# A change to a kernel

A Trainium2 kernel in raw Bass. Each change is traced through the code before it is run; then its result is given, and at the end why.

## The inputs

From the reference program:

~~~python
D_MODEL = 1024
BATCH = 1
SEQ = 1024
DEPTH = 2
DEC_BATCH = 8
DEC_SEQ = 1
PAST_LEN = 2048
PAGE_SIZE = 128
N_MIXERS = 2
N_ATTN_LAYERS = (DEPTH + 1) // 2
N_CONV_LAYERS = DEPTH // 2
N_HEADS = 16
HEAD_DIM = D_MODEL // N_HEADS
CONV_WIDTH = 3
D_FF = -(-8 * D_MODEL // (3 * 256)) * 256
Q_BLOCK = 128
RMS_EPS = 1e-6
FORGET_BIAS_INIT = 3.0
NEG_INF = -1e30
kernel_name = "fox_shortconv_hybrid_step"
_drawn_inputs = setup_inputs
def setup_inputs(seed: int = 0) -> dict:
    key = jax.random.key(seed)
    ks = jax.random.split(key, 24)
    n_pages = PAST_LEN // PAGE_SIZE
    n_used = DEC_BATCH * n_pages
    n_pool = n_used + (n_used + 3) // 4
    f32 = jnp.float32
    nrm = lambda k, shape, scale: jax.random.normal(k, shape, f32) * scale
    page_table = jax.random.permutation(ks[6], n_pool)[:n_used].reshape(DEC_BATCH, n_pages).astype(jnp.int32)
    return {
        "x_prompt": nrm(ks[0], (BATCH, SEQ, D_MODEL), 1.0),
        "x_sample": nrm(ks[1], (DEC_BATCH, DEC_SEQ, D_MODEL), 1.0),
        "cache_k": nrm(ks[2], (N_ATTN_LAYERS, n_pool, PAGE_SIZE, N_HEADS, HEAD_DIM), 1.0),
        "cache_v": nrm(ks[3], (N_ATTN_LAYERS, n_pool, PAGE_SIZE, N_HEADS, HEAD_DIM), 1.0),
        "cache_logf": jax.nn.log_sigmoid(FORGET_BIAS_INIT + nrm(ks[4], (N_ATTN_LAYERS, n_pool, PAGE_SIZE, N_HEADS), 1.0)),
        "state_conv": nrm(ks[5], (N_CONV_LAYERS, DEC_BATCH, CONV_WIDTH - 1, D_MODEL), 1.0),
        "page_table": page_table,
        "norm_mix": 1.0 + nrm(ks[7], (DEPTH, D_MODEL), 0.02),
        "norm_ffn": 1.0 + nrm(ks[8], (DEPTH, D_MODEL), 0.02),
        "w_ffn_in": nrm(ks[9], (DEPTH, D_MODEL, 2 * D_FF), D_MODEL ** -0.5),
        "w_ffn_out": nrm(ks[10], (DEPTH, D_FF, D_MODEL), D_FF ** -0.5),
        "norm_final": 1.0 + nrm(ks[11], (D_MODEL,), 0.02),
        "attn_w_qkvf": nrm(ks[12], (N_ATTN_LAYERS, D_MODEL, 3 * D_MODEL + N_HEADS), D_MODEL ** -0.5),
        "attn_b_f": FORGET_BIAS_INIT + nrm(ks[13], (N_ATTN_LAYERS, N_HEADS), 0.1),
        "attn_w_o": nrm(ks[14], (N_ATTN_LAYERS, D_MODEL, D_MODEL), D_MODEL ** -0.5),
        "conv_w_in": nrm(ks[15], (N_CONV_LAYERS, D_MODEL, 3 * D_MODEL), D_MODEL ** -0.5),
        "conv_kernel": nrm(ks[16], (N_CONV_LAYERS, CONV_WIDTH, D_MODEL), CONV_WIDTH ** -0.5),
        "conv_w_out": nrm(ks[17], (N_CONV_LAYERS, D_MODEL, D_MODEL), D_MODEL ** -0.5),
    }
def setup_inputs(seed=0):
    import zlib
    import numpy as np
    out = dict(_drawn_inputs(seed))
    spreads = {}
    factors = {}
    for name, (base, spread) in spreads.items():
        noise = np.random.default_rng([zlib.crc32(name.encode()), seed]).standard_normal(out[name].shape)
        drawn = base * np.exp(spread * noise) if base else spread * noise
        out[name] = __import__('jax').numpy.asarray(drawn.astype(out[name].dtype))
    for name, factor in factors.items():
        out[name] = (out[name] * factor).astype(out[name].dtype)
    return out
~~~

## The kernel

This version passes the check below. Parts that the changes do not touch are left out, as marked.

~~~python
from contextlib import ExitStack, contextmanager
import concourse.bass as bass
from concourse import mybir
F32 = mybir.dt.float32
F32R = mybir.dt.float32r
BF16 = mybir.dt.bfloat16
I32 = mybir.dt.int32
ALU = mybir.AluOpType
ACT = mybir.ActivationFunctionType
X_AXIS = mybir.AxisListType.X
P = 128
NEG_INF = -1e30
# ... lines 13 to 37 left out
):
    _, S, D = x_prompt.shape
    NSEQ = x_sample.shape[0]
    _, POOL, PAGE, H, DH = cache_k.shape
# ... lines 42 to 44 left out
    KT = D // P
    TT = S // P
    NB = 3
    TB = T // NB
    BANK = 512
# ... lines 50 to 81 left out
    k_pages = cache_k.rearrange("l g p h d -> (l g) p (h d)")
    v_pages = cache_v.rearrange("l g p h d -> (l g) p (h d)")
# ... lines 84 to 95 left out
    def w_tile(w, row, kts, col):
        return w[row:row + kts * P, bass.ds(col, P)].rearrange("(k p) c -> p k c", p=P)
    ctx = ExitStack()
    with ctx:
# ... lines 100 to 103 left out
        PS = ctx.enter_context(nc.psum_tensor("PS", [P, 8 * BANK], F32))
# ... lines 105 to 123 left out
            a_f32 = sb("a_f32", [P, 2 * KT * T - 2 * T], F32, alias)
# ... lines 125 to 129 left out
        a_all = sb("a_all", [P, 2 * KT * T], F32R)
# ... lines 131 to 385 left out
        sa2 = sem("sa2")
        sa3 = sem("sa3")
        sa4 = sem("sa4")
        sa5 = sem("sa5")
        sa6 = sem("sa6")
        sa7 = sem("sa7")
        sa8 = sem("sa8")
        so1 = sem("so1")
        so2 = sem("so2")
        sa9 = sem("sa9")
        oin = [sem(f"oin{s}") for s in range(4)]
        oas = sem("oas")
        bhi = sem("bhi")
        blo = sem("blo")
        xin = sem("xin")
        sil = sem("sil")
        prd = sem("prd")
        cvt = sem("cvt")
        cvp = sem("cvp")
        cvc = sem("cvc")
        g_in = sem("g_in")
        row_mm = sem("row_mm")
        row_sq = sem("row_sq")
        row_bi = sem("row_bi")
        row_rt = sem("row_rt")
        row_dn = sem("row_dn")
        outs = sem("outs")
        NORMS = dict(mix0=0, mix1=1, ffn0=2, ffn1=3, final=4)
        TAP = 5
        PREV = 8
        S_OUT, S_SUM, S_MAX, S_SPREAD = 0, 256, 272, 400
        HQ = H // 4
        def w_slot(n):
            return (n + 1) % 2
        def w_count(n):
            return n // 2 + (2 if n % 2 else 1)
        def unit_cols(n):
            t, c = UNITS[n]
            return c * BANK, min(BANK, P * (t + 1) - c * BANK)
        def turned(part, h, k, future):
            if not future:
                at = P + (2 * part + h) * BANK + 256 * k
                return pt[:, at:at + 256]
            last = 4 * (2 * part + h + 1)
            return pt[:, 0:(last + 1) * P].rearrange("p (b c) -> p b c", c=P)[:, 0:last + 1:last, :]
        def probs(h, t):
            return probs_w[h][{7: 0, 3: 0, 6: 1, 2: 1, 5: 2, 4: 3, 1: 4, 0: 5}[t]]
        LAST = NPAIR - 1
        RAW1 = [KT, KT + HID + 1 + 3 * KT // 2 + KT]
        MM = [[w_count(3 * NPAIR - 1 - s) + KT + l * (4 * (HID - 1) + 3 * KT // 2 + KT) for s in range(2)] for l in range(2)]
        B_TILES = [KT + 1, KT + 1 + HID + 1 + KT]
        def phase(i, n):
            return (NSLOT * i + n - BASE) // PACE, (NSLOT * i + n - BASE) % PACE
        def ctr(*sems):
            return [Count(s) for s in sems]
        block = ctx.enter_context(nc.Block())
        @block.sync
        def _(sp):
            def load_x(c):
                sp.dma_start(xtok[:, :, 2 * P * c:2 * P * (c + 1)], x_tok[:, :, 2 * P * c:2 * P * (c + 1)])\
                  .then_inc(x_c[c], 16)
            for c in range(KT // 2):
                load_x(c)
            sp.dma_start(page_col[:, :], page_table.rearrange("b (g o) -> (b g) o", o=1)).then_inc(misc_in, 16)
            sp.dma_start(bf_bc[:, :], attn_b_f[0:1, :].to_broadcast([P, H])).then_inc(misc_in, 16)
            sp.dma_start(pages_sb[:, :], page_table.rearrange("b (o g) -> o (b g)", o=1)).then_inc(misc_in, 16)
            wl = [Count(w_lod[s]) for s in range(2)]
            def load_w(s, src, kts=KT, cols=P, first=False):
                if not first:
                    sp.wait_ge(w_lod[s], wl[s].up())
                sp.dma_start(raw[s][:, 0:kts, 0:cols], src).then_inc(w_raw[s], 16)
            def load_q(n):
                if n > 0:
                    sp.wait_ge(w_lod[w_slot(n - 1)], w_count(n - 1))
                sp.dma_start(raw[0][:, :, :], w_tile(w_qkvf, 0, KT, n % 3 * D + n // 3 * P)).then_inc(w_raw[0], 16)
            def load_p(m):
                if m >= VSLOT:
                    sp.wait_ge(vfr, m - VSLOT + 1)
                sp.dma_start(vpage[:, m % VSLOT, :], w_qkvf[m % KT * P:(m % KT + 1) * P, m // KT * D:(m // KT + 1) * D])\
                  .then_inc(vin[m % VSLOT], 16)
# ... lines 466 to 479 stand in the diff
                    sp.wait_ge(kml, NPG * b)
                sp.dma_start(q_bc[:, :], q_spill[b:b + 1, :].to_broadcast([P, D])).then_inc(qbi, 16)
            load_q(0)
            sp.wait_ge(rsm, 1)
            sp.wait_ge(hst, 1)
            load_p(0)
            sp.wait_ge(vec_t, 1)
            load_p(1)
            load_p(2)
            for m in range(VSLOT, KT):
                load_p(m)
            sp.wait_ge(xsd, 1)
            sp.dma_start(x_spill.rearrange("k p t -> p k t")[:, :, S:T], xsr[:, :, :]).then_inc(xss, 16)
            load_q(1)
            for m in range(KT, KT + VSLOT):
                load_p(m)
            sp.wait_ge(misc_in, 48)
            sp.wait_ge(ftr, KT)
            sp.wait_ge(sqr, 8)
            for g in range(KSLOT):
                load_k(g)
            sp.wait_ge(q4d[0], 1)
            for j in range(4):
                sp.dma_start(q_spill[:, 256 * j:256 * (j + 1)], qkv4[0][32 * j:32 * j + NSEQ, :]).then_inc(qsp, 16)
            sp.wait_ge(qsp, 64)
            load_query(0)
            load_q(2)
            for m in range(KT + VSLOT, 2 * KT):
                load_p(m)
            load_q(3)
            for m in range(2 * KT, 2 * KT + VSLOT):
                load_p(m)
            for g in range(KSLOT, KSLOT + 3):
                load_k(g)
            sp.wait_ge(ltd, 1)
            sp.dma_start(logf_prompt.rearrange("l o (t p) h -> p (l o t) h", p=P),
                         lt[:, 0:TT * H].rearrange("p (t h) -> p t h", h=H)).then_inc(out0, 16)
            sp.dma_start(logf_sample.rearrange("l b o h -> (l b o) h"), lt[0:NSEQ, TT * H:(TT + 1) * H]).then_inc(out0, 16)
            load_q(4)
            for g in range(KSLOT + 3, KSLOT + FRONT_KEYS):
                load_k(g)
            def store_sample(r, dst):
                sp.wait_ge(q4d[r], 1)
                for j in range(4):
                    sp.dma_start(dst[:, 256 * j:256 * (j + 1)], qkv4[r][32 * j:32 * j + NSEQ, :]).then_inc(out0, 16)
            def pair(i):
                for n in range(NSLOT):
                    if n == 4 and i < LAST:
                        load_q(3 * i + 5)
                    if n == 8 and i < LAST - 1:
                        load_q(3 * i + 6)
                    if n == 0 and 0 < i < LAST:
                        load_q(3 * i + 4)
                    if i == LAST and n == 0:
                        wl[0].value = w_count(3 * NPAIR - 1) - 1
                        load_w(0, w_tile(w_o, 0, 2, 0), 2)
                    if i == LAST and n == 3:
                        sp.wait_ge(mm[w_slot(3 * NPAIR - 1)], w_count(3 * NPAIR - 1))
                        sp.wait_ge(half, 3 * NPAIR)
                        for s in range(2):
                            sp.wait_ge(osp[s], 16 * 2 * 4)
                        for s in range(3):
                            sp.wait_ge(xsp[s], 16 * len(range(s, KT, 3)))
                        sp.wait_ge(xss, 16)
                    if i == LAST and 3 <= n <= 4:
                        for m in range(2 * n - 6, 2 * n - 4):
                            sp.dma_start(o_st[m][:, 0:S], o_spill[m, :, :]).then_inc(oin[m], 16)
                    if i == LAST and 3 <= n <= 6:
                        for m in range(2 * n - 6, 2 * n - 4):
                            sp.dma_start(x_old[:, m, :], x_spill[m, :, :]).then_inc(xin, 16)
                    if i == LAST and n == 10:
                        sp.wait_ge(ktd, 16 * NPAIR)
                        sp.wait_ge(vtd, 16 * NPAIR)
                        wl[1].value = w_count(3 * NPAIR - 2) - 1
                        load_w(1, w_tile(w_o, 0, 2, P), 2)
                    slot = NSLOT * i + n
                    b, r = phase(i, n)
                    if r == PACE - 1 and 1 <= b + 2 < NSEQ:
                        load_query(b + 2)
                    for g in range(NPAGES - KSLOT):
# ... lines 560 to 585 left out
            def ffn_loads(l):
# ... lines 587 to 591 left out
                def outer(j, s):
                    src = w_out[l][j * P:(j + 1) * P, :].rearrange("p (m c) -> p m c", c=P)
                    sp.dma_start(raw[s][:, :, :], src).then_inc(w_raw[s], 16)
# ... lines 595 to 637 left out
        def _(gp):
# ... lines 639 to 680 left out
            gp.indirect_dma_start(out=lf[:, :], out_offset=None, in_=logf_pages,
                                  in_offset=bass.IndirectOffsetOnAxis(ap=page_col[:, 0:1], axis=0)).then_inc(lf_in, 16)
# ... lines 683 to 775 left out
            for m in range(2):
                gp.wait_ge(bhi, m + 1)
                gp.tensor_tensor(bt(0, m)[1][:, 0:S], o_st[m][:, 0:S], bt(0, m)[0][:, 0:S].bitcast(F32), ALU.subtract)\
                  .then_inc(blo, 1)
# ... lines 780 to 783 left out
            def first_lows(l):
# ... lines 785 to 795 left out
                gp.wait_ge(blo, B_TILES[l])
# ... lines 797 to 842 left out
            def inner_low(j):
                gp.wait_ge(bhi, hi_c.up())
                gp.tensor_tensor(fb_lo[:, j % 2, :], f1, fb_hi[:, j % 2, :].bitcast(F32), ALU.subtract).then_inc(blo, 1)
# ... lines 846 to 882 left out
        def _(act):
# ... lines 884 to 909 left out
            def normed(m, x, norm, square_to):
                act.activation(a_hi[:, m, :] if isinstance(m, int) else
                               a_hi[:, bass.ds(m, 1), :].rearrange("p a t -> p (a t)"),
                               x, ACT.Copy, scale=vecs[:, m, NORMS[norm]:NORMS[norm] + 1] if isinstance(m, int) else
                               vecs[:, bass.ds(m, 1), NORMS[norm]:NORMS[norm] + 1].rearrange("p a o -> p (a o)"))\
# ... lines 915 to 1028 left out
            def output_halves(i, jj):
# ... lines 1030 to 1032 left out
                for h in range(2):
                    src = (P - DH, P) if h == 0 else (0, DH)
                    act.activation(o_tmp[h * DH:(h + 1) * DH, :], PS[src[0]:src[1], 6 * BANK + 256 * h:6 * BANK + 256 * (h + 1)],
# ... lines 1036 to 1113 left out
                sample(3)
                exponentials(i, 4)
                normalise(i, 6)
                sample(4)
                if not more:
                    high(0, 2)
                if i == 0:
                    sample_new()
                exponentials(i, 5)
                if i == 0:
                    act.activation(pt[:, 0:P], zeros[:, :], ACT.Copy).then_inc(ptz, 1)
                high_turned(i, 0)
                total(i, 5)
                sample(5)
                exponentials(i, 6)
                high_turned(i, 1)
                normalise(i, 5)
                store_values(i)
                sample(6)
                if more:
                    high_q(3 * i + 5)
                else:
                    early_tile(0)
                exponentials(i, 7)
                high_turned(i, 2)
                total(i, 4)
                sample(7)
                exponentials(i, 8)
                high_turned(i, 3)
                normalise(i, 4)
                sample(8)
                if not more:
                    early_tile(1)
                exponentials(i, 9)
                output_halves(i, 3)
                high_turned(i, 4)
                normalise(i, 3)
                sample(9)
                exponentials(i, 10)
                store_output(i, 3)
                high_turned(i, 5)
                normalise(i, 2)
                sample(10)
                exponentials(i, 11)
                high_turned(i, 6)
                normalise(i, 1)
                sample(11)
                if more:
                    high_keys(i + 1)
                output_halves(i, 2)
                high_turned(i, 7)
                if more:
                    high_query(i + 1)
                normalise(i, 0)
                if more:
                    select(i + 1)
                else:
                    high(1, 2)
                if i < LAST - 1:
                    high_q(3 * i + 6)
                sample(12)
                store_output(i, 2)
                high_turned(i, 8)
                sample(13)
                output_halves(i, 1)
                high_turned(i, 9)
                sample(14)
            wr[0].value = 16 * (3 * NPAIR)
            done[0].value, done[1].value = w_count(3 * NPAIR - 1) - 1, w_count(3 * NPAIR - 2) - 1
            for i in range(NPAIR):
                pair(i)
            store_output(LAST, 1)
            output_halves(LAST, 0)
            store_output(LAST, 0)
            act.wait_ge(sa9, NSEQ)
            act.activation(b01[0][:, 0:2, S:T], o_smp[:, 0:2, :], ACT.Copy).then_inc(bhi, 1)
            act.wait_ge(oas, 1)
            for m in range(2, KT + 2):
                if m >= 4:
                    high(m % 2, 2)
                if m < KT:
                    act.wait_ge(oin[m % 4], 16 * (m // 4 + 1))
                    if m == 7:
                        act.wait_ge(blo, 4)
                    act.activation(bt(0, m)[0], o_st[m][:, 0:T], ACT.Copy).then_inc(bhi, 1)
            def final_rows():
                for u in range(TT + 1):
                    n = NSEQ if ROWS[u] == TT else P
                    for side, ss in enumerate((ss_a, ss_b)):
                        act.wait_ge(row_mm, 2 * u + side + 1)
                        act.activation(sq_junk[0:n, side * BANK:(side + 1) * BANK], row_bank(u, side), ACT.Square,
                                       accum_out=row_col(ss, u)).then_inc(row_sq, 1)
                    act.wait_ge(row_bi, u + 1)
                    act.wait_ge(row_sq, 2 * u + 2)
                    act.activation(row_col(r_col, u), row_col(ss_b, u), ACT.Sqrt, bias=row_col(r_bias, u), scale=1.0 / D)\
                       .then_inc(row_rt, 1)
            def w_highs(l, j):
                jj = HID * l + j
                order, sums_ = (FIRST_HI, FIRST_SUMS) if j == 0 else (STEADY, STEADY_SUMS)
                sat = {c: n + 1 for n, c in enumerate(sums_)}
                for c in order:
                    if c == 0:
                        act.wait_ge(w_raw[0], wr[0].value + 16 * max(1, 2 * j))
                    if c == 6:
                        act.wait_ge(w_raw[1], wr[1].value + 16 * (j + 1))
                    if c in sat:
                        act.wait_ge(wss, 4 * jj + sat[c])
                    if j > 0:
                        act.wait_ge(mms, 7 * (jj - 1) + c + 1)
                    x = {0: raw[0][:, 0:HK, :], 4: raw[0][:, HK:KT, :], 6: raw[1][:, HK:KT, :]}[c] if c in (0, 4, 6) \
                        else W(j, c)[2]
                    act.activation(W(j, c)[0], x, ACT.Copy).then_inc(whs, 1)
                    yield c
            def halves(i, norm):
                m, s = MSEQ[i], i % 2
                act.wait_ge(ev[s], evc[s].up())
                at = 1 if m < HK else 5
                act.activation(c_f32[:, m % HK, at:at + 2, :], x_res[:, m, :].rearrange("p (h n) -> p h n", h=2), ACT.Copy,
                               scale=vecs[:, m, NORMS[norm]:NORMS[norm] + 1]).then_inc(ahi, 1)
                squares_free()
                squares(x_res[:, m, :], f1)
            ctc = Count(ctd)
            def high_sums(i):
                m = MSEQ[i]
                act.wait_ge(ctd, ctc.up())
                c = slice(0, 2) if m < HK else slice(2, 7)
                act.activation(c_hi[:, m % HK, c, :], c_f32[:, m % HK, c, :], ACT.Copy).then_inc(chi, 1)
            def sums_pass(l, norm):
                w = w_highs(l, 0)
                for i in range(KT):
                    if i >= KT - 2:
                        next(w)
                    if i == 2 and l == 1:
                        act.wait_ge(outs, 32)
                    halves(i, norm)
                    if i + 2 < KT:
                        high(i % 2, 6)
                    if i == KT - 1:
                        next(w)
                        next(w)
                        next(w)
                    high_sums(i)
                roots(RS_FIRST)
                for _ in w:
                    pass
            pr = Count(prd)
            def inner_high(j):
                act.wait_ge(prd, pr.up())
                act.activation(fb_hi[:, j % 2, :], f1, ACT.Copy).then_inc(bhi, 1)
            def gate_silu(jj):
                act.wait_ge(iv, 8 * jj + 7)
                act.activation(f0, f0, ACT.Silu).then_inc(sil, 1)
            def ffn_highs(l, norm):
                for j in range(HID):
                    jj = HID * l + j
                    if j > 0:
                        act.wait_ge(w_raw[0], wr[0].value + 16 * (2 * (j - 1) + 3))
                        for s in range(2):
                            act.wait_ge(mm[s], done[s].value + 1 + 4 * (j - 1))
                        act.activation(w_hi[0][:, :, :], raw[0][:, :, :], ACT.Copy).then_inc(w_hid[0], 1)
                        inner_high(j - 1)
                    act.wait_ge(mms, 7 * jj + 1)
                    act.activation(two(f0[:, 0:HN]), pairbank(0), ACT.Copy).then_inc(iu, 1)
                    if j < HID - 1:
                        for c in w_highs(l, j + 1):
                            if c == 5:
                                gate_silu(jj)
# ... lines 1281 to 1344 left out
        def _(pe):
# ... lines 1346 to 1528 left out
            def transposes(src, n):
                for t in range(4):
                    ins = pe.transpose(bank(4 + n, t * P, (t + 1) * P), src[:, (4 * n + t) * P:(4 * n + t + 1) * P],
# ... lines 1532 to 1657 left out
            bl = Count(blo)
# ... lines 1659 to 1670 left out
            pe.wait_ge(blo, 2)
# ... lines 1672 to 1675 left out
            def out_pass(l, n, ready, first=0):
                for i in range(first, KT):
# ... lines 1678 to 1680 left out
                    for q, m in enumerate(PASS[n]):
                        if i == 0:
                            pe.wait_ge(blo, ready[q])
# ... lines 1684 to 1716 left out
            def final_product():
# ... lines 1718 to 1720 left out
                pe.wait_ge(blo, bl.up())
# ... lines 1722 to 1725 left out
                pe.wait_ge(blo, bl.up())
# ... lines 1727 to 1729 left out
                for u in range(2, TT + 1):
                    turned_in(u)
                    if u == 4:
                        pe.wait_ge(blo, bl.up())
# ... lines 1734 to 1801 left out
            def out_tile(l, j):
# ... lines 1803 to 1809 left out
                pe.wait_ge(blo, bl.up())
# ... lines 1811 to 1828 left out
            def last_first():
                pe.wait_ge(w_lod[0], wlo[0].up())
                pe.wait_ge(blo, bl.up())
# ... lines 1832 to 1835 left out
                pe.wait_ge(blo, bl.up())
                for m in range(2):
                    inner_steps(m, [(*K21, False, True)], [NB - 1])
                pe.wait_ge(blo, bl.up())
# ... lines 1840 to 1857 left out
            pe.wait_ge(blo, 3)
# ... lines 1859 to 1880 left out
        def _(dve):
# ... lines 1882 to 1887 left out
            def low_normed(m, x, norm):
# ... lines 1889 to 1891 left out
                else:
                    out = a_lo[:, bass.ds(m, 1), :].rearrange("p a t -> p (a t)")
                    hi = a_hi[:, bass.ds(m, 1), :].rearrange("p a t -> p (a t)")
                    g = vecs[:, bass.ds(m, 1), NORMS[norm]:NORMS[norm] + 1].rearrange("p a o -> p (a o)")
# ... lines 1896 to 2010 left out
            def sample_output(b):
                dve.wait_ge(so2, b + 1)
                for c in range(2):
                    for e in range(2):
                        r = slice(e * DH, (e + 1) * DH)
                        src = bank(7, S_OUT + c * P, S_OUT + (c + 1) * P).rearrange("p (j n) -> p j n", n=32)
                        dst = o_smp[:, :, b:b + 1].rearrange("p (j c) b -> p j (c b)", c=2)
                        ins = dve.tensor_copy(dst[r, :, c:c + 1], src[r, :, 2 * c + e:2 * c + e + 1])
# ... lines 2019 to 2228 left out
            dve.wait_ge(blo, 2)
            dve.tensor_tensor(b01[0][:, 2:4, S:T], o_smp[:, 0:2, :], b01[0][:, 0:2, S:T].bitcast(F32), ALU.subtract)\
               .then_inc(blo, 1)
            dve.wait_ge(oas, 1)
            bl = Count(blo)
            def out_low(m):
                dve.wait_ge(bhi, m + 2)
                dve.tensor_tensor(bt(0, m)[1], o_st[m][:, 0:T], bt(0, m)[0].bitcast(F32), ALU.subtract).then_inc(blo, 1)
            def tile(t, m):
                return t[:, bass.ds(m, 1), :].rearrange("p a t -> p (a t)")
# ... lines 2239 to 2254 left out
            def add_ring(m):
# ... lines 2256 to 2258 left out
                for at, first, n in ring_parts(m):
                    src = PS[:, first * BANK:(first + n) * BANK].rearrange("p (b n) -> p b n", b=n)[:, :, 0:TB]
                    ins = dve.tensor_tensor(x[:, at:at + n, :], src, x[:, at:at + n, :], ALU.add)
# ... lines 2262 to 2291 left out
                        low_sums(i)
                low_sums(KT - 1)
                for s in range(2):
                    evc[s].value = done[s].value - done0[s]
            sl = Count(sil)
            prc = Count(prd)
            def inner(j):
                dve.wait_ge(iv, 8 * j + 8)
                then(dve.tensor_tensor(f1, f1, rinv[:, :], ALU.mult))
                dve.wait_ge(sil, sl.up())
                dve.tensor_tensor(f1, f1, f0, ALU.mult).then_inc(prd, 1)
                prc.up()
                bl.up()
            def inner_half(h, j):
                r = slice(h * HN, (h + 1) * HN)
                dve.tensor_tensor(f1[:, r], f1[:, r], f0[:, r], ALU.mult).then_inc(prd, 1)
                prc.up()
            def inner_half_low(h, q):
                r = slice(h * HN, (h + 1) * HN)
                dve.wait_ge(bhi, bh.value + HID + (1 if h == 0 else 0))
                dve.tensor_tensor(fb_lo[:, q, r], f1[:, r], fb_hi[:, q, r].bitcast(F32), ALU.subtract).then_inc(blo, 1)
                bl.up()
            def root_half(h):
                r = slice(h * HN, (h + 1) * HN)
                dve.reciprocal(rinv[:, r], rinv[:, r]).then_inc(rr, 1)
                rrc.up()
            def ffn(l, norm):
                g0, g1, u0, u1 = f0[:, 0:HN], f0[:, HN:T], f1[:, 0:HN], f1[:, HN:T]
                rqc.up()
                dve.wait_ge(rq, rqc.up())
                root_half(0)
                for j in range(HID):
                    jj = HID * l + j
                    if j > 0:
                        inner(jj - 1)
                    dve.wait_ge(iu, jj + 1)
                    dve.wait_ge(mms, 7 * jj + 3)
                    dve.wait_ge(blo, bl.value)
                    dve.tensor_tensor(two(u0), pairbank(2), two(g0), ALU.add).then_inc(iv, 1)
                    dve.wait_ge(iv, 8 * jj + 1)
                    dve.tensor_tensor(two(g1), pairbank(1), two(u0), ALU.add).then_inc(iv, 1)
                    dve.wait_ge(iv, 8 * jj + 2)
                    dve.wait_ge(mms, 7 * jj + 4)
                    dve.tensor_tensor(two(u1), pairbank(3), two(g1), ALU.add).then_inc(iv, 1)
                    dve.tensor_tensor(two(u0), pairbank(3), two(u0), ALU.add).then_inc(iv, 1)
                    if j == 0:
                        root_half(1)
                        dve.wait_ge(rr, rrc.value)
                    dve.wait_ge(mms, 7 * jj + 5)
                    dve.tensor_tensor(two(g0), pairbank(0), two(g0), ALU.add).then_inc(iv, 1)
                    dve.wait_ge(iv, 8 * jj + 3)
                    dve.wait_ge(mms, 7 * jj + 6)
                    dve.tensor_tensor(two(g1), pairbank(2), two(g1), ALU.add).then_inc(iv, 1)
                    dve.wait_ge(iv, 8 * jj + 6)
                    dve.tensor_tensor(f0, f0, rinv[:, :], ALU.mult).then_inc(iv, 1)
                    if j == HID - 1:
                        then(dve.tensor_tensor(u1, u1, rinv[:, HN:T], ALU.mult))
                    dve.wait_ge(mms, 7 * jj + 7)
                    dve.tensor_tensor(two(u0), pairbank(3), two(u0), ALU.add).then_inc(iv, 1)
                    if 0 < j < HID - 1:
                        for m in range(KT):
                            add_ring(m)
                dve.wait_ge(sil, sl.up())
                inner_half(1, jj)
                dve.wait_ge(iv, 8 * jj + 8)
                then(dve.tensor_tensor(u0, u0, rinv[:, 0:HN], ALU.mult))
                inner_half(0, jj)
                inner_half_low(1, (HID - 1) % 2)
                inner_half_low(0, (HID - 1) % 2)
                bh.value = bh.value + HID + 1
                for s in range(2):
                    evc[s].value = done[s].value - done0[s]
                if norm == "final":
                    final_rows()
                else:
                    for m in range(KT + 1):
                        if m < KT:
                            add_out(m, m % 2)
                        if m > 0:
                            dve.wait_ge(ev[1 - m % 2], evc[1 - m % 2].up())
# ... lines 2372 to 2385 stand in the diff
                    out_low(m + 4)
            bh.value = bl.value = B_TILES[0]
            sums_pass("ffn0")
            ffn(0, "mix1")
            then(dve.memset(t2[:, 0:2], 0.0))
            for i in range(KT // 2):
                for m in range(2):
                    f = 2 * i + m
                    def vec(a, b=None, f=f):
                        return vecs[:, f, a:b or a + 1]
                    dve.wait_ge(blo, bl.value)
                    read_out(m, t0[:, :]).then_inc(ev[m], 1)
                    evc[m].up()
                    read_out(1 - m, t1[:, :]).then_inc(ev[1 - m], 1)
                    evc[1 - m].up()
                    read_out(m, t2[:, 2:T + 2]).then_inc(ev[m], 1)
                    dve.wait_ge(ev[m], evc[m].up())
                    dve.wait_ge(ev[1 - m], evc[1 - m].value)
                    then(dve.tensor_tensor(t2[:, 2:T + 2], t2[:, 2:T + 2], t1[:, :], ALU.mult))
                    dve.tensor_copy(conv_rows[:, f, :], t2[:, S:T + 2])\
                       .then_inc(cvt, 1)
                    then(dve.tensor_scalar(t3[:, :], t2[:, 2:T + 2], vec(TAP + 2), None, ALU.mult))
                    then(dve.scalar_tensor_tensor(out=t3[:, 0:S], in0=t2[:, 1:S + 1], scalar=vec(TAP + 1),
                                                  in1=t3[:, 0:S], op0=ALU.mult, op1=ALU.add))
                    if f == KT - 1:
                        add_out(0, 0)
                    then(dve.scalar_tensor_tensor(out=t3[:, 0:S], in0=t2[:, 0:S], scalar=vec(TAP),
                                                  in1=t3[:, 0:S], op0=ALU.mult, op1=ALU.add))
                    for j in (1, 0):
                        prev = vec(PREV, 24).rearrange("p (b j) -> p b j", j=2)[:, :, j]
                        then(dve.scalar_tensor_tensor(out=t3[:, S:T], in0=prev, scalar=vec(TAP + j),
                                                      in1=t3[:, S:T], op0=ALU.mult, op1=ALU.add))
                    if f == KT - 1:
                        add_out(1, 1)
                    dve.tensor_tensor(t3[:, :], t3[:, :], t0[:, :], ALU.mult).then_inc(prd, 1)
                    dve.wait_ge(prd, prc.up())
                    if f == KT - 1:
                        add_out(2, 0)
                    dve.wait_ge(bhi, bh.up())
                    dve.tensor_tensor(bt(1, f)[1], t3[:, :], bt(1, f)[0].bitcast(F32), ALU.subtract).then_inc(blo, 1)
                    bl.up()
            for m in range(3, KT):
                add_out(m, m % 2)
            sums_pass("ffn1")
            ffn(1, "final")
_INS = ["x_prompt", "x_sample", "cache_k", "cache_v", "cache_logf", "state_conv", "page_table",
        "norm_mix", "norm_ffn", "w_ffn_in", "w_ffn_out", "norm_final",
        "attn_w_qkvf", "attn_b_f", "attn_w_o", "conv_w_in", "conv_kernel", "conv_w_out"]
def kernel(**inputs):
    import numpy as _np
    import concourse.bacc as _bacc
    from concourse.bass_utils import run_bass_kernel_spmd as _run
    nc = _bacc.Bacc("TRN2", target_bir_lowering=False, num_devices=1, dynamic_dma_scratch_size=4096)
    arrays, args = {}, []
    for name in _INS:
        a = _np.ascontiguousarray(inputs[name])
        arrays[f"in_{name}"] = a
        args.append(nc.dram_tensor(f"in_{name}", a.shape, mybir.dt.from_np(a.dtype), kind="ExternalInput").ap())
    b, s, d = inputs["x_prompt"].shape
    db, ds, _ = inputs["x_sample"].shape
    la, _, _, h, dh = inputs["cache_k"].shape
    lc, _, w1, _ = inputs["state_conv"].shape
    outs = [(b, s, d), (db, ds, d), (la, b, s, h, dh), (la, b, s, h, dh), (la, b, s, h),
            (la, db, ds, h, dh), (la, db, ds, h, dh), (la, db, ds, h), (lc, b, w1, d), (lc, db, w1, d)]
    for i, shape in enumerate(outs):
        args.append(nc.dram_tensor(f"out_{i}", shape, F32, kind="ExternalOutput").ap())
    fox_shortconv_hybrid_step(nc, *args)
    r = _run(nc, [arrays], core_ids=[0])
    return tuple(r.results[0][f"out_{i}"] for i in range(len(outs)))
~~~

## The check

Each version is built for the chip and then run in the instruction-level simulator with its race detector on. The run must end, and the outputs must be finite and agree with the reference within bounds. A version can fail by a data race, a semaphore race, a deadlock, NaN or inf, wrong values, a read of memory that it has not written, or a refusal by the build. The simulator fills memory that was never written with NaN and refuses most reads of bytes that still belong to an earlier tile.

## Change 1, to the kernel above

~~~diff
--- before.py
+++ after.py
@@ -466,14 +466,14 @@
             def page_id(n):
                 return sp.value_load(pages_sb[0:1, bass.ds(n, 1)], min_val=0, max_val=POOL - 1)
             def load_k(n):
+                src = k_pages[bass.ds(page_id(n), 1), :, :].rearrange("a p n -> p (a n)")
                 if n >= KSLOT:
                     sp.wait_ge(kfr, n - KSLOT + 1)
-                src = k_pages[bass.ds(page_id(n), 1), :, :].rearrange("a p n -> p (a n)")
                 sp.dma_start(kpage[:, n % KSLOT, :], src).then_inc(kin[n % KSLOT], 16)
             def load_v(n):
                 m = NPROJ + n
+                src = v_pages[bass.ds(page_id(n), 1), :, :].rearrange("a p n -> p (a n)")
                 sp.wait_ge(vfr, m - VSLOT + 1)
-                src = v_pages[bass.ds(page_id(n), 1), :, :].rearrange("a p n -> p (a n)")
                 sp.dma_start(vpage[:, m % VSLOT, :], src).then_inc(vin[m % VSLOT], 16)
             def load_query(b):
                 if b > 0:
@@ -2372,14 +2372,14 @@
                             low_normed(m - 1, x_res[:, m - 1, :], norm)
                     reciprocals()
             done0 = [done[s].value for s in range(2)]
-            out_low(2)
-            out_low(3)
             dve.wait_ge(xin, 16 * KT)
             for m in range(KT):
                 s = m % 2
                 dve.wait_ge(mm[s], done[s].up())
                 dve.tensor_tensor(blocks(x_res[:, m, :]), group(s), blocks(x_old[:, m, :]), ALU.add).then_inc(ev[s], 1)
                 if m == 1:
+                    out_low(2)
+                    out_low(3)
                     for n in range(2):
                         dve.wait_ge(osp[n], 16 * 2 * NPAIR)
                 if m + 4 < KT:
~~~

### Trace

1. Hunks in order.
 - `load_k`: `src`, which calls `page_id(n)`, now precedes the wait on `kfr`. Touches `pages_sb`, an SP register, `kpage`, `kin`.
 - `load_v`: the same with `vfr`, `vpage`, `vin`.
 - DVE, before the output adds: `out_low(2)` and `out_low(3)` are removed.
 - DVE, inside the add loop at `m == 1`: both are inserted after the add of column 1 and before the `osp` waits. Touches `blo`, `bhi`, `bt(0, 2)`, `bt(0, 3)`, `o_st[2]`, `o_st[3]`.

2. `load_k`. Could the page number be read before `pages_sb` holds it? SP runs `sp.wait_ge(misc_in, 48)` ahead of `for g in range(KSLOT): load_k(g)`, so all three 16-count loads have landed. For n = KSLOT the register load comes first, then `wait_ge(kfr, 1)`, then the DMA. The wait still precedes the write of `kpage[:, n % KSLOT, :]`. The address depends only on `pages_sb`, which no printed line rewrites. Closed.

3. `load_v`. The DMA still follows `sp.wait_ge(vfr, m - VSLOT + 1)`. The page loads start after the projection loads, which sit behind the same `misc_in` wait in the printed stream. The calls themselves are left out. No slot ordering changes.

4. Values of `blo` before the move. GpSimd gives 1 and 2 (`for m in range(2)`). DVE waits for 2, writes the S:T low and makes 3. Then `out_low(2)` makes 4, `out_low(3)` makes 5, and the loop's `out_low(m + 4)` makes 6, 7, 8, 9 for tiles 4 to 7. `B_TILES[0]` is KT + 1 = 9, which agrees.

5. Values after the move. m = 0: add column 0, skip the `m == 1` block, then `m + 4 < KT` issues `out_low(4)`, so `blo` becomes 4. m = 1: add column 1, `out_low(2)` makes 5, `out_low(3)` makes 6, the `osp` waits follow, `out_low(5)` makes 7. m = 2, 3: tiles 6 and 7 make 8 and 9. From m = 4 none. The total stays 9, but the meaning of 4, 5 and 6 changed.

6. Deadlock? `out_low(4)` waits `bhi >= 6`. Two early highs and the ACT S:T copy give 3; ACT m = 2, 3, 4 give 4, 5, 6. ACT m = 4 calls `high(0, 2)`, whose body is not printed; it should need a raw weight and the slot released by column 0. The `load_w(..., w_tile(w_o, 0, 2, ...), 2)` loads and `high(..., 2)` show that the first product pass uses two contraction tiles, 0 and 1, whose lows are `blo` 1 to 3. PE's `pe.wait_ge(blo, 2)` and `pe.wait_ge(blo, 3)` need no moved low. Columns 0 and 1 can therefore finish before tiles 2 and 3 have lows. No cycle appears in the printed lines.

7. Who uses the fourth increment? ACT has `if m == 7: act.wait_ge(blo, 4)` ahead of `act.activation(bt(0, m)[0], o_st[m][:, 0:T], ACT.Copy)`. In the old order, 4 means `out_low(2)` is complete: its read of `o_st[2][:, 0:T]` is over. Nothing in computing the high of tile 7 needs a low of tile 2, so the wait guards storage that the write of `bt(0, 7)[0]` reuses. The allocation is left out, but a guard of exactly 4 rather than 3 points at an operand of `out_low(2)`.

8. Does another wait still order it? In the new order 4 is met by `out_low(4)`, issued in m = 0. ACT's `high(1, 2)` at m = 7 is the sixth high; reusing slot 1 asks for the product of column 3. With two PSUM groups, column 3 asks for `ev[1]` from column 1's add. DVE issues `out_low(2)` only after that add. The chain ends one instruction too early, and `oin[3]` concerns only the load of tile 7. No printed edge runs from `out_low(2)` completing to ACT's write. A late read and the write are unordered, even if the clocks usually separate them.

9. PE's `pe.wait_ge(blo, ready[q])` for the second pass. The `ready` values are left out. If they are 4 and 5 for tiles 2 and 3, they now certify tiles 4 and 2, not 2 and 3. Later `ev` waits may follow `out_low(3)` in DVE issue order and would then cover both lows, but PE's lines for them are left out. Possible second race on `bt(0, 2)[1]` or `bt(0, 3)[1]`.

10. Other consumers: GpSimd waits `blo >= B_TILES[l]` = 9, and DVE sets `bl.value = B_TILES[0]`; both need all nine, still sound. The operands of the moved instructions are unchanged and legal.

11. Weighing. The SP hunks are harmless and the run should end. The leading fault is ACT's guard `blo >= 4`, now met by tile 4 while `out_low(2)` may still read what `bt(0, 7)[0]` overwrites; the PE count comes second. The remaining doubt is the unseen overlay and `ready` list. A data race report is forecast.

Verdict before the run: it fails with a data race (chance of passing: 14 in 100).

### Result

The version failed with a data race.

~~~text
RaceCondition: Single-core race (core 0)
WRITE(a_all) without proper synchronization with prior op READ(a_f32) which is DVE instruction #864, but this WRITE is only synchronized with DVE instructions through #863.
Prior Instruction I-31177 : DVE TensorTensor wait:S[bhi]>=4 out=[dt.float32r@wb_set+4128:[[9288, 128], [1, 1032]]] in=[dt.float32@a_f32_set+12384:[[14448, 128], [1, 1032]], dt.float32@wb_set:[[9288, 128], [1, 1032]]] op=AluOpType.subtract  update:S[blo]++1
Current Instruction I-8354 : ACT Activation wait:S[blo]>=4 out=[dt.float32r@a_all_set+12384:[[16512, 128], [1, 1032]]] in=[dt.float32@c_f32_set+6192:[[14448, 128], [1, 1032]], 0, 1, 0] func=ActivationFunctionType.Copy  update:S[bhi]++1
~~~

## Trying a fix

Steps 5 to 8 found it: DVE #864, waiting `bhi` >= 4, is `out_low(2)`, reading `a_f32_set+12384`; ACT's tile 7 write to `a_all_set+12384` waits `blo` >= 4, now reached by `out_low(4)`. A repair restores 2, 3, 4 order, so left-out `ready` counts keep their meaning too.

~~~diff
--- before.py
+++ after.py
@@ -2381,7 +2381,8 @@
                     out_low(2)
                     out_low(3)
+                    out_low(4)
                     for n in range(2):
                         dve.wait_ge(osp[n], 16 * 2 * NPAIR)
-                if m + 4 < KT:
+                if 0 < m < KT - 4:
                     out_low(m + 4)
             bh.value = bl.value = B_TILES[0]
~~~

Counts 4 to 9 again name tiles 2 to 7, so `blo` >= 4 covers the read of `o_st[2]`, and the total stays 9. The new risk is a deadlock: tile 4's low now follows the add of column 1. ACT reaches its first printed `blo` wait only at m = 7, and columns 0 and 1 likely need tiles 0 and 1 alone, so no cycle shows. Left-out waits keep some doubt. Chance of passing: 88 in 100.

The patched version failed with a data race.

~~~text
RaceCondition: Single-core race (core 0)
WRITE(a_all) without proper synchronization with prior op READ(a_f32) which is DVE instruction #864, but this WRITE is only synchronized with DVE instructions through #863.
Prior Instruction I-31177 : DVE TensorTensor wait:S[bhi]>=5 out=[dt.float32r@wb_set+5160:[[9288, 128], [1, 1032]]] in=[dt.float32@a_f32_set+13416:[[14448, 128], [1, 1032]], dt.float32@wb_set+1032:[[9288, 128], [1, 1032]]] op=AluOpType.subtract  update:S[blo]++1
Current Instruction I-31191 : DVE TensorTensor wait:S[bhi]>=9 out=[dt.float32r@a_all_set+13416:[[16512, 128], [1, 1032]]] in=[dt.float32@c_f32_set+6192:[[14448, 128], [1, 1032]], dt.float32@a_all_set+12384:[[16512, 128], [1, 1032]]] op=AluOpType.subtract  update:S[blo]++1
~~~

### A second try, on top of the first

The first race is gone: ACT's tile 7 write is no longer reported. The order patch fell short of a second race. Now #864 is `out_low(3)` (`bhi` >= 5), reading `a_f32_set+13416`; the writer is `out_low(7)` (`bhi` >= 9), whose output `a_all_set+13416` reuses it. ACT's `blo` >= 4 covers `out_low(2)`, #863, and the high of tile 7 passes that on through `bhi`. Before the change, `out_low(3)` preceded the add of column 0, so the column products likely carried its completion back through `ev` and `mm`; now it follows the add of column 1. Queue order alone does not supply the edge. ACT has to wait for 5, the count of `out_low(3)`, before giving `bhi` 9. A wait on DVE itself would also do, but this one changes a number in an existing wait.

~~~diff
--- before.py
+++ after.py
@@ -1195,5 +1195,5 @@
                     act.wait_ge(oin[m % 4], 16 * (m // 4 + 1))
                     if m == 7:
-                        act.wait_ge(blo, 4)
+                        act.wait_ge(blo, 5)
                     act.activation(bt(0, m)[0], o_st[m][:, 0:T], ACT.Copy).then_inc(bhi, 1)
             def final_rows():
~~~

With `blo` >= 5 both early lows are complete before ACT writes tile 7's high, and the ninth `bhi` carries that to `out_low(7)`. No deadlock shows: `out_low(3)` needs only `bhi` >= 5 and the add of column 1, both reached before ACT's m = 7. Later increments follow the counted ones in DVE order. The remaining risk is a left-out reader or writer that leaned on the old position before column 0. Chance of passing: 86 in 100.

The patched version passed the check.

The run confirms that restored counts and ACT's wait for 5 satisfy the check; it was not run on a chip. The patch cures both races with real waits. It gives up `out_low(4)` ahead of the column 1 add, while the moved calls and SP hunks stay. Neither edit was shown sufficient alone: the first failed, the second was never run without it. The `ev` and `mm` route and the needs of columns 0 and 1 were guesses at left-out lines.

## Why change 1 failed

The rule, from the code, is that `blo` is one shared count, so a threshold names an instruction only through issue order. Before the change, increment 4 came from `out_low(2)`, which is what ACT's guard on tile 7 relied on.

The second fault has its own rule: queue order on DVE does not stand in for completion, so a DVE write over bytes that an earlier DVE instruction reads needs a chain of waits back to that read, or an explicit drain between the two. In the old order `out_low(3)` came before the adds, whose `ev` counts likely returned to DVE through PE and `mm[s]` before `out_low(7)`. Once it followed the add of column 1, that add's count no longer covered it, and in the first try's order a guard of 4 stopped one increment short. Restoring the tile order cleared the first pair alone, as the first try's run showed; the wait for 5 cleared the second.

On the first pair, ACT against DVE, a chip is exposed too: the Trainium skill's architecture page says engines run in parallel, ordered only by semaphores. The second pair lies on one engine, so that argument does not reach it; there the race detector's report is the evidence. Whether timing would lose data is not run.

The trace in hindsight. Step 7, with the counts of step 5, decided it, and step 8 found why no other edge helped: the chain ends at column 1's add. Step 3 is false in one statement: the printed stream issues the first projection loads, from `load_p(0)` to the loop `range(KT, KT + VSLOT)`, before `sp.wait_ge(misc_in, 48)`, and only the later ones follow it. Its conclusion about the `vfr` wait does not depend on that. The recount holds: `out_low(4)` makes 4, tiles 2, 3 and 5 make 5, 6 and 7, and the total is 9. Step 7 inferred the shared storage from the constant 4, because the allocation is left out; the message's two +12384 offsets support it. Step 6 relied on the unprinted body of `high`; the patched version ran to its end, although it issues `out_low(4)` later than the version that step 6 weighed. Step 9 rested on the unseen `ready` values and stays open for the failing version. The patched version restores 4 for tile 2 and 5 for tile 3, so it does not have that mismatch. The trace did not follow the storage of `o_st[3]`, which `out_low(7)` overwrites from the same engine; the first try's run brought that race out.

To carry over. When instructions that increment a shared semaphore are reordered, renumber every increment and check each fixed threshold, on every engine, for which instruction it now certifies, including waits that guard reuse of a buffer rather than its data. Check also which waits the moved instructions had gained from their old place in the queue, even against later writes on the same engine.
